# A change to a kernel

A Trainium2 kernel in raw Bass. Each change is traced through the code before it is run; then its result is given, and at the end why.

## The inputs

From the reference program:

~~~python
D_MODEL = 1024
BATCH = 1
SEQ = 1024
DEPTH = 1
MLA_HEADS = 8
MLA_NOPE = 64
MLA_ROPE = 32
MLA_V = 64
MLA_QK = MLA_NOPE + MLA_ROPE
MLA_Q_RANK = 256
MLA_KV_RANK = 128
RET_HEADS = 4
RET_DK = 64
RET_DV = 128
CHUNK = 128
Q_BLOCK = 128
D_FF = 4 * D_MODEL
ROPE_BASE = 10000.0
EPS = 1e-5
MLA_WIDTH = MLA_HEADS * MLA_V
RET_WIDTH = RET_HEADS * RET_DV
MIX_WIDTH = MLA_WIDTH + RET_WIDTH
ALPHA = (2.0 * DEPTH) ** 0.25
BETA = (8.0 * DEPTH) ** -0.25
IN_SPLITS = (MLA_Q_RANK, MLA_KV_RANK, MLA_ROPE,
             RET_HEADS * RET_DK, RET_HEADS * RET_DK, RET_WIDTH, RET_WIDTH)
IN_WIDTH = sum(IN_SPLITS)
IN_OFFSETS = tuple(int(v) for v in np.cumsum(IN_SPLITS)[:-1])
CHUNK_2 = 64
MEM_LEN = 256
EPS_2 = 1e-6
DA_HEADS = 4
DA_QK_DIM = D_MODEL // 16
DA_V_DIM = 2 * DA_QK_DIM
DA_QK_COLS = DA_HEADS * 2 * DA_QK_DIM
DA_WIDTH = DA_HEADS * DA_V_DIM
GLA_HEADS = 4
GLA_K_DIM = D_MODEL // 16
GLA_V_DIM = D_MODEL // 8
GLA_QK_COLS = GLA_HEADS * GLA_K_DIM
GLA_GATE_RANK = 16
def setup_inputs(seed=0):
    out = dict(first_inputs(seed))
    for name, value in second_inputs(seed + 1).items():
        if name != "x":
            out[name + "_2"] = value
    return out
def setup_inputs(seed=0):
    import zlib
    import numpy as np
    out = dict(_drawn_inputs(seed))
    spreads = {}
    factors = {'mla_q_norm': 8.0,
     'w_uq': 3.151,
     'mla_kv_norm': 5.114,
     'ret_gn_g': 4.909,
     'ret_gn_b': 5.673,
     'da_q_norm_2': 3.379,
     'da_k_norm_2': 3.148,
     'da_out_norm_2': 3.391,
     'gla_out_norm_2': 3.862,
     'norm_cross_2': 5.33,
     'norm_mem_2': 7.755,
     'cross_q_norm_2': 6.221,
     'cross_k_norm_2': 8.0,
     'b_group_2': 47.416,
     'b_expert_2': 33.08,
     'norm_ffn_2': 8.0}
    for name, (base, spread) in spreads.items():
        noise = np.random.default_rng([zlib.crc32(name.encode()), seed]).standard_normal(out[name].shape)
        drawn = base * np.exp(spread * noise) if base else spread * noise
        out[name] = __import__('jax').numpy.asarray(drawn.astype(out[name].dtype))
    for name, factor in factors.items():
        out[name] = (out[name] * factor).astype(out[name].dtype)
    return out
~~~

## The kernel

This version passes the check below. Parts that the changes do not touch are left out, as marked.

~~~python
import itertools
import math
from contextlib import ExitStack
import numpy as np
import concourse.bass as bass
from concourse import mybir
F32 = mybir.dt.float32
F32R = mybir.dt.float32r
I32 = mybir.dt.int32
U32 = mybir.dt.uint32
BF16 = mybir.dt.bfloat16
ALU = mybir.AluOpType
# ... lines 13 to 21 left out
SL = 4096
# ... lines 23 to 55 left out
    def __init__(self, pool, name, by=1):
        self.pool, self.by = pool, by
        self.h, self.n = pool.pop() if pool else (pool.new(name), 0)
        self.base = self.n
    def up(self):
        self.n += self.by
        return self.h
# ... lines 63 to 67 left out
    def close(self):
        assert all(h is not self.h for h, _ in self.pool)
        self.pool.append((self.h, self.n))
# ... lines 71 to 77 left out
    def wait_ge(self, h, v):
        if v > self.seen.get(id(h), 0):
            self.eng.wait_ge(h, v)
            self.seen[id(h)] = v
def program(nc, X, out, cst, scr):
    ctx = ExitStack()
    with ctx:
# ... lines 85 to 92 left out
        PS = ctx.enter_context(nc.psum_tensor("PS", [128, 8, 512], F32))
        pe, dve, act, gps, sp = nc.tensor, nc.vector, nc.scalar, nc.gpsimd, nc.sync
        P, V, A, G, S = Waits(pe), Waits(dve), Waits(act), Waits(gps), Waits(sp)
# ... lines 96 to 98 left out
        def by_dve(name):
            return Sig(v_pool, name)
        def by_act(name):
            return Sig(a_pool, name)
        def by_pool(name):
            return Sig(g_pool, name)
        def landed(name):
            return Sig(d_pool, name, 16)
        def close(*sigs):
            for s_ in sigs:
                s_.close()
        def fetched(name):
            return Sig(f_pool, name, 16)
        vs, as_, gs = by_dve("dve_step"), by_act("act_step"), by_pool("pool_step")
        area = [ExitStack(), None]
        ctx.callback(lambda: area[0].close())
        def layout(*parts, rows=None, tail=()):
            area[0].close()
            area[0] = ExitStack()
            assert sum(n for _, n, _ in parts) <= 9 * SL
            rows = [("ROWS" + parts[0][0], 2 * SL, F32)] if rows is None else rows
            new = [area[0].enter_context(nc.sbuf_tensor(nm, [128, n], ty)) for nm, n, ty in rows + list(parts) + list(tail)]
            return new[len(rows):] if len(rows) == 1 and rows[0][0] != "XR" else new
        XR, area[1], CSN = layout(("BIG", 9 * SL, F32), rows=[("XR", 2 * SL, F32)], tail=[("CSN", 768, F32)])
        def slot(i, n=1):
            if i < 2:
                return XR[:, i * SL:(i + n) * SL]
            return area[1][:, (i - 2) * SL:(i - 2 + n) * SL]
# ... lines 127 to 129 left out
        def mm(o, pairs, start=True, stop=True):
            for n, (l, r) in enumerate(pairs):
                ins = pe.matmul(o, l, r, start=(start and n == 0), stop=(stop and n == len(pairs) - 1), skip_group_check=True)
            return ins
        def mm3(o, quads, start=True):
            pairs = []
            for lh, ll, rh, rl in quads:
                pairs += [(lh, rh), (ll, rh), (lh, rl)]
            return mm(o, pairs, start)
# ... lines 139 to 151 left out
        XRES = slot(0, 2).rearrange("p (t d) -> p t d", t=8)
        XT = slot(2, 2).rearrange("p (c n) -> p c n", c=8)
        U = slot(4, 2).rearrange("p (t d) -> p t d", t=8)
        def bc(i):
            return BC[:, i * 1024:(i + 1) * 1024]
        def kmajor(s, src, off=0):
            k, n = src.shape[0] // 128, src.shape[1]
            return slot(s)[:, off:off + k * n].rearrange("p (k n) -> p k n", k=k), src.rearrange("(k p) n -> p k n", p=128)
# ... lines 160 to 163 left out
        bank = [(vs.h, 0)] * 8
# ... lines 165 to 177 left out
        ROWS = slot(10)[:, 3072:3200]
# ... lines 179 to 189 left out
        for name, src in VECS:
# ... lines 191 to 204 left out
        ce, cs = st("ce", 8), st("cs", 8)
# ... lines 206 to 327 left out
        mv = st("mv", 16).rearrange("p (t n) -> p t n", t=8)
        rst = st("rst", 8)
# ... lines 330 to 410 left out
        def dve_ln_stats(t, var):
            V.wait_ge(*vs.last)
            for h in range(2):
                dve.bn_stats(bst[:, h, :], XRES[:, t, 512 * h:512 * h + 512]).then_inc(vs.up(), 1)
            V.wait_ge(*vs.last)
            dve.bn_aggr(mv[:, t, :], bst).then_inc(var.up(), 1)
# ... lines 417 to 463 left out
        bank[0], bank[1], bank[2], bank[3] = fm_ev[13], fm_ev[14], fm_ev[15], fm_ev[16]
        bank[4], bank[5], bank[6], bank[7] = mod_row[3], mod_row[2], mod_ok[1], cols_ok[1]
# ... lines 466 to 604 left out
        bank[0], bank[1], bank[2], bank[3] = lat_cp[5], lat_cp[6], lat_cp[7], lat_cp[8]
        bank[5], bank[7] = ar_ok[2], nlam_ok[1]
# ... lines 607 to 647 left out
        def pe_ret():
            P.wait_ge(*cst2_in[1])
            for t in range(8):
                xt = [XT[:, k, 128 * t:128 * t + 128] for k in range(8)]
# ... lines 652 to 780 left out
        bank[0], bank[1], bank[2], bank[3] = rq_cp[8], rv_cp[8], r_silu[8], r_sta[8]
        bank[4], bank[5], bank[6], bank[7] = rk_ev[8], r_sc[8], r_xi[8], r_add[8]
# ... lines 783 to 850 left out
        bank[0], bank[1] = lt_ev[5], lt_ev[6]
# ... lines 852 to 855 left out
        for g in range(2):
# ... lines 857 to 887 left out
            def act_turn_heads(t):
                A.wait_ge(*m_tq[t + 1])
                act.activation(QT[0:96, :, 128 * t:128 * t + 128], h4(PS[0:96, 2, :]), ACT.Copy,
                               scale=96.0 ** -0.5).then_inc(m_qt.up(), 1)
# ... lines 892 to 1058 left out
        def piece(wr, wd, order, i):
            n, kh = divmod(i, 2)
            r0 = 128 * order[4 * kh]
            return (wr[:, 2048 * kh:2048 * kh + 2048].rearrange("p (k n) -> p k n", k=4),
                    wd[r0:r0 + 512, 512 * n:512 * n + 512].rearrange("(k p) n -> p k n", p=128))
        def row_done(t):
            return 9 + t
        def project(tag, x_mm, wd, src, scale_of, areas, first_load, pe_ready, act_ready, dve_ready, dve_evac, evac_done,
# ... lines 1067 to 1101 left out
            def pe_project():
                for m in range(8):
                    pe_turn(m)
                for k_, (n, t, kh) in enumerate(steps):
# ... lines 1106 to 1111 left out
                    rows_ = slice(128 * t, 128 * t + 128)
# ... lines 1113 to 1124 left out
            def act_project():
                act_ready()
                for m in range(16):
                    th, c = m // 8, order[m % 8]
                    A.wait_ge(*x_tr[m + 1])
                    act.activation(xh3[:, c, 512 * th:512 * th + 512], PS[:, m % 4, :], ACT.Copy,
                                   scale=scale_of(c)).then_inc(x_hi.up(), 1)
# ... lines 1132 to 1203 left out
        def wo_evac(t, n, ps):
            x = XRES[:, t, 512 * n:512 * n + 512]
            o = WPT[next(wo_k) % 2]
            dve.tensor_tensor(o, ps, GT1[:, 512 * n:512 * n + 512], ALU.mult).then_inc(vs.up(), 1)
# ... lines 1208 to 1215 stand in the diff
        HHH = FHH[:, :].rearrange("p (c n) -> p c n", c=4)
        HLL = FHL[:, :].rearrange("p (c n) -> p c n", c=4)
        QB = [CSN[:, 0:512], C("dec")]
        w1, w2 = X["w_ff1"][0], X["w_ff2"][0]
        chunks = []
# ... lines 1221 to 1228 stand in the diff
        f_tr, f1_mm, f2_mm, u_tr = by_pe("f_tr"), by_pe("f1_mm"), by_pe("f2_mm"), by_pe("u_tr")
        f_q, f_hi, f1_relu, f1_hi, fc_hi = (by_act(n) for n in ("f_q", "f_hi", "f1_relu", "f1_hi", "fc_hi"))
        f_lo, f1_lo, f2_ev, fc_lo = (by_dve(n) for n in ("f_lo", "f1_lo", "f2_ev", "fc_lo"))
        f1_sq, x1_ok, x2_p, fg_ok = by_dve("f1_sq"), by_pool("x1_ok"), by_pool("x2_p"), by_pool("fg_ok")
        fw_in = [landed(f"fw_in{i}") for i in range(2)]
        l1g_in, l1b_in, l2g_in, l2b_in = (fetched(n) for n in ("l1g_in", "l1b_in", "l2g_in", "l2b_in"))
# ... lines 1235 to 1241 stand in the diff
            g, w = divmod(i, 4)
            if w < 2:
                return f1_mm[8 * g + 2 * w + 6]
            return f2_mm[16 * g + 8 * (w - 2) + 8] if g < 7 else f2_mm[126 + w - 2 + 1]
        def sp_ff():
            for i in range(32):
                S.wait_ge(*(fc_lo[i - 1] if i >= 2 else wo_mm[20]))
                sp.dma_start(chunk(FWR, i), chunks[i].rearrange("(k p) n -> p k n", p=128)).then_inc(fw_in[i % 2].up(), 16)
# ... lines 1250 to 1291 left out
        def pe_ff():
            for g in range(8):
                for m, (cc, fb, th) in enumerate(F1):
# ... lines 1295 to 1302 left out
                    mm3(PS[:, m % 4, :], [(wh[:, k, 128 * fb:128 * fb + 128], wl[:, k, 128 * fb:128 * fb + 128],
                                           XHH[:, k, 512 * th:512 * th + 512], XLL[:, k, 512 * th:512 * th + 512])
                                          for k in range(8)]).then_inc(f1_mm.up(), 1)
                for k_, (n, t) in enumerate(f2_steps(g)):
                    ci = 4 * g + 2 + n
                    q = 16 * g + k_
                    wh, wl = chunk(FWH, ci), chunk(FWL, ci)
                    P.wait_ge(*fc_lo[ci + 1])
                    P.wait_ge(*f1_lo[8 * g + (4 if t < 4 else 8)])
# ... lines 1312 to 1330 stand in the diff
                if g == 0:
                    act_ff_turn(1, range(8))
                for m, (cc, fb, th) in enumerate(F1):
                    q = 8 * g + m
                    A.wait_ge(*f1_mm[q + 1])
# ... lines 1336 to 1343 left out
                    if g:
                        A.wait_ge(*f2_mm[16 * g])
                    act.copy(HHH[:, 2 * cc + fb, 512 * th:512 * th + 512], QB[q % 2]).then_inc(f1_hi.up(), 1)
# ... lines 1347 to 1349 left out
            for t in range(8):
                act_ln_std(t, ln2_var, ln2_std)
# ... lines 1352 to 1361 stand in the diff
        def act_rms(t, sq, ms, std):
            s_ = ss8[:, t:t + 1]
            act.activation(U[:, t, :], XRES[:, t, :], ACT.Square, accum_out=s_).then_inc(sq.up(), 1)
            A.wait_ge(*ms[t + 1])
            act.activation(s_, s_, ACT.Sqrt).then_inc(std.up(), 1)
        def x2_done(q, t):
            q.wait_ge(*(x2_v if t % 2 else x2_p)[t // 2 + 1])
# ... lines 1369 to 1377 left out
        def dve_u(t):
            V.wait_ge(*um_std[t + 1])
            dve.reciprocal(ss8[:, t:t + 1], ss8[:, t:t + 1]).then_inc(um_r.up(), 1)
# ... lines 1381 to 1388 left out
        def dve_ff():
            for g in range(8):
# ... lines 1391 to 1407 left out
                for k_, (n, t) in enumerate(f2_steps(g)):
                    x = XRES[:, t, 512 * n:512 * n + 512]
                    ps = PS[:, 4 + k_ % 4, :]
                    V.wait_ge(*f2_mm[16 * g + k_ + 1])
                    V.wait_ge(*x1_ok[t + 1])
                    if g == 0:
                        dve.scalar_tensor_tensor(out=x, in0=x, scalar=ALPHA, in1=ps, op0=ALU.mult,
                                                 op1=ALU.add).then_inc(f2_ev.up(), 1)
                    else:
                        V.wait_ge(*f2_ev[16 * (g - 1) + 16])
                        dve.tensor_tensor(x, x, ps, ALU.add).then_inc(f2_ev.up(), 1)
# ... lines 1419 to 1438 stand in the diff
            dve.tensor_tensor(XRES[:, t, :], XRES[:, t, :], bc(3), ALU.add).then_inc(x2_v.up(), 1)
        x2_mul = by_pool("x2_mul")
        def pool_gated(g, n):
# ... lines 1442 to 1444 left out
            w = chunk(FWR, i)
# ... lines 1446 to 1499 left out
        bank[3] = mod_ok[2]
# ... lines 1501 to 1512 left out
        bank[4], bank[5], bank[6], bank[7] = f2_ev[125], f2_ev[126], f2_ev[127], f2_ev[128]
        close(wo_mm, wo_ev, f_tr, f_hi, f_q, f_lo, f1_relu, f1_sq, f1_hi, f1_lo, fc_hi, ab2_ok, ln1_done, x2_mul, ln2_nb, um_r)
        close(x1_mul, ln2_var, ln2_done, ln2_std, um_sq, um_std, x1_ok, x0_ok, fg_ok)
        close(mod_mm, mod_tr, mod_row, mod_ok, mod2_tr, fm_ev, gt_in, modr_in)
# ... lines 1517 to 1530 stand in the diff
        def sp_gla():
            S.wait_ge(*fc_lo[32])
# ... lines 1533 to 1542 stand in the diff
            gps.dma_start(GW[0:16, :], X["gla_gate_w_2"][0]).then_inc(gw_in.up(), 16)
            gps.dma_start(GW[16:17, :], X["gla_gate_b_2"][0].rearrange("(a n) -> a n", a=1)).then_inc(gw_in.up(), 16)
        LA, KE, LB = bc(2)[:, 0:256], bc(2)[:, 256:512], bc(2)[:, 512:768]
        g_z, g_l, g_v, g_kt, g_pp, g_pf, g_u0, g_u1, g_g, g_o = (
            by_pe("gla_" + n) for n in ("z", "l", "v", "kt", "pp", "pf", "u0", "u1", "g", "o"))
        a_ln, a_ee, a_ep, a_en, a_el, a_vg, a_ke, a_sq, a_eg = (
            by_act("gla_" + n) for n in ("ln", "ee", "ep", "en", "el", "vg", "ke", "sq", "eg"))
        v_la, v_k4, v_k3, v_k2, v_past, v_fut, v_q1, v_at0, v_at, v_s1, v_s0, v_ss, v_sg, v_go, v_eld = (
            by_dve("gla_" + n) for n in ("la", "k4", "k3", "k2", "past", "fut", "q1", "at0", "at", "s1", "s0", "ss",
                                         "sg", "go", "eld"))
# ... lines 1553 to 1559 stand in the diff
            A.wait_ge(*v_la[t])
            act.activation(LB, PS[:, 2, 0:256], ACT.Abs).then_inc(as_.up(), 1)
            A.wait_ge(*as_.last)
            act.activation(LB, LB, ACT.Exp, scale=-1.0).then_inc(as_.up(), 1)
            A.wait_ge(*as_.last)
            act.activation(LB, LB, ACT.Ln, bias=1.0).then_inc(a_ln.up(), 1)
        def dve_gate(t):
            V.wait_ge(*a_ln[t + 1])
            V.wait_ge(*g_l[3 * t])
            dve.scalar_tensor_tensor(out=LA, in0=PS[:, 2, 0:256], scalar=0.0, in1=LB, op0=ALU.min,
                                     op1=ALU.subtract).then_inc(v_la.up(), 1)
        GQK = [(th, fb) for th in range(2) for fb in range(4)]
# ... lines 1572 to 1614 stand in the diff
            dve.tensor_copy(GR[0:16, 512 * th:512 * th + 512], PS[0:16, 4 + 2 * th, :]).then_inc(gr_ok.up(), 1)
        def dve_gla_in():
            V.wait_ge(*f2_mm[128])
# ... lines 1618 to 1647 stand in the diff
        VG = bc(1)[:, 0:512]
# ... lines 1649 to 1656 left out
            return x[64 * (h % 2):64 * (h % 2) + 64, 128 * (h // 2) + a:128 * (h // 2) + b]
# ... lines 1658 to 1721 stand in the diff
                    for hp in range(2):
# ... lines 1723 to 1731 stand in the diff
                ins.then_inc(g_kt.up(), 1)
                P.wait_ge(*v_past[t + 1])
                for freed in ((v_go[t],) if t else (bank[6], bank[7])):
                    P.wait_ge(*freed)
                for h in range(4):
                    ins = mm(of_head(h), [(head(K2, h), head(Q2, h))])
# ... lines 1738 to 1743 left out
                P.wait_ge(*a_vg[t + 1])
# ... lines 1745 to 1750 left out
                if t < 7:
# ... lines 1752 to 1760 stand in the diff
                P.wait_ge(*v_q1[t + 1])
                for h in range(4):
                    mm(of_head(h)[0:64, :], [(head(Q1, h, 0, 64), head(SS0, h))], start=False)
                P.wait_ge(*v_s1[t + 1])
                for h in range(4):
                    ins = mm(of_head(h)[64:128, :], [(head(Q1, h, 64, 128), head(SS1, h))], start=False)
# ... lines 1767 to 1772 stand in the diff
                act.activation(EE, PS[:, 5, 0:256], ACT.Exp).then_inc(a_ee.up(), 1)
                A.wait_ge(*g_pp[t])
                act.activation(EP, PS[:, 4, 0:256], ACT.Exp).then_inc(a_ep.up(), 1)
                A.wait_ge(*g_pf[t])
                act.activation(EN, PS[:, 4, 0:256], ACT.Exp, scale=-1.0).then_inc(a_en.up(), 1)
                A.wait_ge(*g_o[t])
                act.activation(EL, PS[:, 3, 0:256], ACT.Exp).then_inc(a_el.up(), 1)
                A.wait_ge(*g_v[t + 1])
                act.copy(VG, PS[:, 0, :]).then_inc(a_vg.up(), 1)
                A.wait_ge(*g_kt[t + 1])
                act.copy(KE, PS[:, 2, 0:256]).then_inc(a_ke.up(), 1)
                if t < 7:
# ... lines 1785 to 1799 stand in the diff
        def dve_gla_out(t):
            V.wait_ge(*a_sq[t + 1])
            dve.tensor_reduce(gss[:, 4 * t:4 * t + 4], h4(SQ), AX, ALU.add).then_inc(v_ss.up(), 1)
            dve_silu(SGS[t], PS[:, 1, :], a_eg[t + 1], v_sg)
            V.wait_ge(*v_sg[t + 1])
            dve.tensor_tensor(by_pair(GO[:, t, :]), by_pair(SGS[t]), in_banks(0), ALU.mult).then_inc(v_go.up(), 1)
        def dve_gla():
            V.wait_ge(*gq_a[4])
# ... lines 1808 to 1815 left out
            for t in range(8):
# ... lines 1817 to 1841 left out
                V.wait_ge(*v_s0[t])
                V.wait_ge(*g_o[t])
                dve.tensor_tensor(h2(SS1), h2(SS0), ELD[:, :, 0:1].to_broadcast([128, 2, 128]), ALU.mult).then_inc(vs.up(), 1)
                V.wait_ge(*vs.last)
                V.wait_ge(*g_u0[t + 1])
                dve.tensor_tensor(SS1, SS1, PS[:, 4, 0:256], ALU.add).then_inc(v_s1.up(), 1)
                V.wait_ge(*v_s1[t + 1])
                if t == 7:
# ... lines 1850 to 1856 stand in the diff
                V.wait_ge(*vs.last)
                V.wait_ge(*g_u1[t + 1])
                dve.tensor_tensor(SS0, SS0, PS[:, 5, 0:256], ALU.add).then_inc(v_s0.up(), 1)
# ... lines 1860 to 1871 stand in the diff
        DK = slot(3).rearrange("p (h n) -> p h n", h=4)
# ... lines 1873 to 1880 left out
        DB = (0, 2, 3, 5)
# ... lines 1882 to 1890 left out
        mem_in, ckv_in = landed("mem_in"), [landed(f"ckv_in{i}") for i in range(8)]
# ... lines 1892 to 1895 left out
        def sp_ckv(i):
            n, kh = divmod(i, 2)
# ... lines 1898 to 1920 left out
        def act_mem_turn(p):
            A.wait_ge(*mt_tr[p + 1])
            A.wait_ge(*v_go[8])
            for c in (2 * p, 2 * p + 1):
                act.activation(MEMT[0][:, c, :], PS[:, 6 + p % 2, 256 * (c % 2):256 * (c % 2) + 256], ACT.Copy,
                               scale=cols["nmem"][:, c:c + 1]).then_inc(mt_ok.up(), 1)
# ... lines 1927 to 1929 left out
            gps.tensor_copy(MEMT[1], MEMT[0]).then_inc(mt_copy.up(), 1)
# ... lines 1931 to 1937 stand in the diff
            S.wait_ge(*dw_lo[6])
# ... lines 1939 to 1948 left out
            return dn_ok[q + 1] if q < 16 else dv_ok[q - 15]
# ... lines 1950 to 1962 stand in the diff
                    pe_da_turn(DA_DONE.index(k_ - 2))
                if 39 <= k_ < 43:
                    pe_mem_turn(k_ - 39)
# ... lines 1966 to 1972 stand in the diff
        def quarters(ap):
            return ap.rearrange("p (h n) -> p h n", h=4)
        EYE_R, CHM_R = DMASK[:, 0:128], DMASK[:, 128:256]
        dmask_ok = by_act("dmask_ok")
        def act_da_mask():
            act.copy(EYE_R, C("ident")).then_inc(dmask_ok.up(), 1)
            act.copy(CHM_R, C("chm")).then_inc(dmask_ok.up(), 1)
# ... lines 1980 to 2047 left out
        bank[0], bank[2], bank[3], bank[5] = dv_ok[5], dv_ok[6], dv_ok[7], dv_ok[8]
        bank[1], bank[6], bank[7] = v_sg[8], mt_ok[6], mt_ok[8]
        bank[4] = dqk_ok[16]
# ... lines 2051 to 2096 left out
        def pe_ckv(n):
            for x in range(CK_FROM[n], CK_FROM[n + 1]):
                k, at = divmod(x, 16)
                n_, t = divmod(k, 2)
                kk, hh = divmod(at, 2)
# ... lines 2102 to 2111 left out
        def act_ckv(n):
            if n in CK_LAST:
                k = CK_LAST.index(n)
                n_, t = divmod(k, 2)
# ... lines 2116 to 2296 left out
        sp_da_back1()
        pool_ck_norm()
# ... lines 2299 to 2305 stand in the diff
        wo2_ev, uc_sq, uc_ms, uc_std, uc_ok = (by_dve("wo2_ev"), by_act("uc_sq"), by_dve("uc_ms"), by_act("uc_std"),
                                               by_dve("uc_ok"))
# ... lines 2308 to 2382 left out
        def act_ck_turn(p):
            t, dc = divmod(p, 2)
            A.wait_ge(*ck_tr[p + 1])
            act.activation(CK4[:, dc, :, 128 * t:128 * t + 128], h4(PS[:, p, :]), ACT.Copy,
                           scale=cols["ckn"][:, dc:dc + 1]).then_inc(ck_ok.up(), 1)
# ... lines 2388 to 2402 left out
        def dve_ux(m):
# ... lines 2404 to 2406 left out
            dve.scalar_tensor_tensor(out=CXL3[:, c, :], in0=PS[:, m % (4, 2)[th], :], scalar=ncr[:, c:c + 1],
                                     in1=CXH3[:, c, :].bitcast(F32), op0=ALU.mult, op1=ALU.subtract).then_inc(ux_lo.up(), 1)
        wo2_mm = by_pe("wo2_mm")
        project("wo2", wo2_mm, X["w_o_2"][0], lambda t, c: MIX2[c // 4][:, t, 128 * (c % 4):128 * (c % 4) + 128],
                         lambda c: dag if c < 4 else cols["glon"], (QXH, QXL, QWR, QWH, QWL), wo2_first, wo2_pe_ready,
                         wo2_act_ready, wo2_dve_ready, add_rows(wo2_ev), wo2_ev,
                         wo2_dve_after, wo2_act_after, wo2_pe_after, LATE_FIRST,
# ... lines 2414 to 2420 stand in the diff
            dve_cw(i)
        CQ = slot(10)[:, 0:1024]
# ... lines 2423 to 2504 left out
        def act_cross():
# ... lines 2506 to 2509 left out
            for t in range(8):
                for dc in range(2):
                    A.wait_ge(*cq_tr[2 * t + dc + 1])
                    A.wait_ge(*cs_mm[t])
                    act.activation(CQT[:, dc, :, :], h4(PS[:, 2 + dc, :]), ACT.Copy,
                                   scale=cols["cqn"][:, dc:dc + 1]).then_inc(cqt_ok.up(), 1)
# ... lines 2516 to 2569 left out
        bank[0] = bank[1] = cq_ok[8]
        bank[2], bank[3], bank[4], bank[5] = cqt_ok[15], cqt_ok[16], cp_ok[32], cp_ok[32]
        bank[6] = bank[7] = co_ok[8]
# ... lines 2573 to 2707 left out
        def sp_fetch(e, i):
            w_, j, hf = e.order[i]
            src, b = (weg, weu, wed)[w_], e.columns[j]
            if i >= NR:
                S.wait_ge(*e.w_lo[i - NR + 1])
            if b < 32:
                src = src[b]
            else:
                at = sp.value_load(OVI[0:1, b - 32:b - 31], min_val=0, max_val=31)
                src = src[bass.ds(at, 1), :, :].rearrange("a k n -> (a k) n")
# ... lines 2718 to 3189 left out
        P, V, A, G, S = outside
# ... lines 3191 to 3209 left out
~~~

## The check

Each version is built for the chip and then run in the instruction-level simulator with its race detector on. The run must end, and the outputs must be finite and agree with the reference within bounds. A version can fail by a data race, a semaphore race, a deadlock, NaN or inf, wrong values, a read of memory that it has not written, or a refusal by the build. The simulator fills memory that was never written with NaN and refuses most reads of bytes that still belong to an earlier tile.

## Change 1, to the kernel above

~~~diff
--- before.py
+++ after.py
@@ -1208,8 +1208,8 @@
             V.wait_ge(*vs.last)
             dve.scalar_tensor_tensor(out=x, in0=x, scalar=ALPHA, in1=o, op0=ALU.mult, op1=ALU.add).then_inc(wo_ev.up(), 1)
         wo_k = itertools.count()
-        FXH, FXL, FHH, FHL, FWR, FWH, FWL = layout(
-            ("FXH", 2 * SL, F32R), ("FXL", 2 * SL, F32R), ("FHH", SL, F32R), ("FHL", SL, F32R),
+        FHH, FHL, FXL, FXH, FWR, FWH, FWL = layout(
+            ("FHH", SL, F32R), ("FHL", SL, F32R), ("FXL", 2 * SL, F32R), ("FXH", 2 * SL, F32R),
             ("FWR", SL, F32), ("FWH", SL, F32R), ("FWL", SL, F32R))
         XHH = FXH[:, :].rearrange("p (c n) -> p c n", c=8)
         XLL = FXL[:, :].rearrange("p (c n) -> p c n", c=8)
@@ -1221,8 +1221,11 @@
         for g in range(8):
             chunks += [w1[:, 512 * g + 256 * cc:512 * g + 256 * cc + 256] for cc in range(2)]
             chunks += [w2[512 * g:512 * g + 512, 512 * n:512 * n + 512] for n in range(2)]
+        DXL0, DWL, DXL8, DWH, DMASK = (x[:, :] for x in layout(
+            ("DPAD0", 2 * SL, F32), ("DWL", SL, F32R), ("DPAD1", 3 * SL, F32), ("DXL8", SL, F32R), ("DPAD2", SL, F32),
+            ("DWH", SL, F32R), rows=[("DPADR", SL, F32), ("DXL0", SL, F32R)],
+            tail=[("DPADM", 512, F32), ("DMASK", 256, F32R)]) if "PAD" not in x.name)
         area[1], = layout(("BIG2", 9 * SL, F32))
-        XT = slot(2, 2).rearrange("p (c n) -> p c n", c=8)
         U = slot(4, 2).rearrange("p (t d) -> p t d", t=8)
         ss8 = st("ss8", 8)
         nm = cols["nmix"]
@@ -1235,7 +1238,47 @@
         ln2_var, ln2_done, ln2_std = by_dve("ln2_var"), by_act("ln2_done"), by_act("ln2_std")
         x1_mul, ln2_nb, x2_v, um_r = by_dve("x1_mul"), by_dve("ln2_nb"), by_dve("x2_v"), by_dve("um_r")
         nb8 = st("nb8", 8)
-        um_sq, um_std, u_ok, xt3_a = by_act("um_sq"), by_act("um_std"), by_act("u_ok"), by_act("xt3_a")
+        um_sq, um_std, u_ok = by_act("um_sq"), by_act("um_std"), by_act("u_ok")
+        def by_c(x):
+            return x.rearrange("p (c n) -> p c n", c=8)
+        def by_k(x, th):
+            return x.rearrange("p (k n) -> p k n", k=4)[:, :, 512 * th:512 * th + 512]
+        GXH = [by_c(FXH[:, 0:SL]), by_c(FWH[:, :])]
+        GXL = [by_c(FXH[:, SL:2 * SL]), by_c(DXL0)]
+        gx_hi, gx_lo = by_act("gx_hi"), by_dve("gx_lo")
+        gqk_in, gv_in, gg_in = (landed(n_) for n_ in ("gqk_in", "gv_in", "gg_in"))
+        gw_hi, gw_lo = by_act("gw_hi"), by_dve("gw_lo")
+        GRAW = [slot(8), slot(8), slot(10), slot(10), slot(4), slot(4)]
+        GLOW = [DXL8, DXL8, FWL[:, :], FWL[:, :], FXL[:, 0:SL], FXL[:, 0:SL]]
+        GHIGH = [by_k(FHH[:, :], 0), by_k(FHL[:, :], 0), by_k(FHH[:, :], 1), by_k(FHL[:, :], 1)]
+        GHIGH += [x.rearrange("p (k n) -> p k n", k=4) for x in (DXL8[:, 0:2048], DXL8[:, 2048:4096])]
+        def g_part(x, i):
+            return x[i][:, 2048 * (i % 2):2048 * (i % 2) + 2048].rearrange("p (k n) -> p k n", k=4)
+        def g_weights(m, k):
+            i = 2 * m + k // 4
+            return GHIGH[i][:, k % 4, :], g_part(GLOW, i)[:, k % 4, :]
+        def act_gcut(i, *free):
+            A.wait_ge(*(gqk_in, gv_in, gg_in)[i // 2][1])
+            for f in free:
+                A.wait_ge(*f)
+            act.copy(GHIGH[i], g_part(GRAW, i)).then_inc(gw_hi.up(), 1)
+        def dve_gcut(i):
+            V.wait_ge(*gw_hi[i + 1])
+            w = g_part(GRAW, i)
+            dve.tensor_tensor(g_part(GLOW, i), w, GHIGH[i].bitcast(F32), ALU.subtract).then_inc(gw_lo.up(), 1)
+        def act_gx(m):
+            th, c = divmod(m, 8)
+            A.wait_ge(*u_tr[m + 1])
+            if th:
+                A.wait_ge(*f2_mm[128])
+            act.activation(GXH[th][:, c, :], PS[:, c % 4, :], ACT.Copy, scale=nm[:, c:c + 1]).then_inc(gx_hi.up(), 1)
+        def dve_gx(m):
+            th, c = divmod(m, 8)
+            if th:
+                V.wait_ge(*x_out[1][4])
+            V.wait_ge(*gx_hi[m + 1])
+            dve.scalar_tensor_tensor(out=GXL[th][:, c, :], in0=PS[:, c % 4, :], scalar=nm[:, c:c + 1],
+                                     in1=GXH[th][:, c, :].bitcast(F32), op0=ALU.mult, op1=ALU.subtract).then_inc(gx_lo.up(), 1)
         def chunk(t_, i):
             return t_[:, 2048 * (i % 2):2048 * (i % 2) + 2048].rearrange("p (k n) -> p k n", k=8 if i % 4 < 2 else 4)
         def chunk_used(i):
@@ -1312,19 +1355,14 @@
                     P.wait_ge(*(f2_ev[q - 3] if q >= 4 else f_lo[13 + k_]))
                     mm3(PS[:, 4 + k_ % 4, :], [(HHH[:, k, 128 * t:128 * t + 128], HLL[:, k, 128 * t:128 * t + 128],
                                                 wh[:, k, :], wl[:, k, :]) for k in range(4)]).then_inc(f2_mm.up(), 1)
-            pe_u_turn(0)
-        def pe_u_turn(th):
+            pe_u_turn(0, range(8))
+        def pe_u_turn(th, cs):
             P.wait_ge(*u_ok[4 * th + 4])
-            for c in range(8):
-                P.wait_ge(*(u_done(8 * th + c - 3) if 8 * th + c >= 4 else f1_sq[61 + c]))
+            for c in cs:
+                P.wait_ge(*(gx_lo[8 * th + c - 3] if 8 * th + c >= 4 else f1_sq[61 + c]))
                 for u_ in range(4):
                     ins = tr(PS[:, c % 4, 128 * u_:128 * u_ + 128], U[:, 4 * th + u_, 128 * c:128 * c + 128])
                 ins.then_inc(u_tr.up(), 1)
-        def u_done(m):
-            if m <= 8:
-                return xt3_a[m]
-            return xt3_a[8 + (m - 7) // 2] if m % 2 else xt3_v[(m - 8) // 2]
-        xt3_v = by_dve("xt3_v")
         def act_ff():
             for g in range(8):
                 act_cut(4 * g + 1)
@@ -1352,10 +1390,11 @@
                 A.wait_ge(*ln2_nb[t + 1])
                 act.activation(XRES[:, t, :], XRES[:, t, :], ACT.Identity, scale=rst[:, t:t + 1],
                                bias=nb8[:, t:t + 1]).then_inc(ln2_done.up(), 1)
+                if t in (3, 4):
+                    act_gcut(t - 3, f2_mm[120])
                 if t == 5:
-                    for c in range(8):
-                        A.wait_ge(*u_tr[c + 1])
-                        act.activation(XT[:, c, 0:512], PS[:, c % 4, :], ACT.Copy, scale=nm[:, c:c + 1]).then_inc(xt3_a.up(), 1)
+                    for m in range(8):
+                        act_gx(m)
                 if t:
                     act_u(t - 1)
             act_u(7)
@@ -1419,20 +1458,29 @@
                     if g < 7 and n == 1 and t == 0:
                         dve_cut(4 * g + 4)
                     if g == 7 and n == 1:
-                        if t >= 2:
-                            dve_u(t - 2)
-                        if t and t % 2 == 0:
-                            dve_x2(t - 1)
-                        V.wait_ge(*f2_ev.last)
-                        dve_ln_stats(t, ln2_var)
-                        V.wait_ge(*ln2_std[t + 1])
-                        dve.reciprocal(rst[:, t:t + 1], rst[:, t:t + 1]).then_inc(vs.up(), 1)
-                        V.wait_ge(*vs.last)
-                        dve.scalar_tensor_tensor(out=nb8[:, t:t + 1], in0=mv[:, t, 0:1], scalar=-1.0, in1=rst[:, t:t + 1],
-                                                 op0=ALU.mult, op1=ALU.mult).then_inc(ln2_nb.up(), 1)
+                        if t < 6:
+                            dve_ln2(t)
+                        if t in (3, 4):
+                            dve_gcut(t - 3)
+            for m in range(8):
+                dve_gx(m)
+            dve_ln2(6)
+            dve_ln2(7)
             dve_u(6)
             dve_x2(7)
             dve_u(7)
+        def dve_ln2(t):
+            if t >= 2:
+                dve_u(t - 2)
+            if t and t % 2 == 0:
+                dve_x2(t - 1)
+            V.wait_ge(*f2_ev.last)
+            dve_ln_stats(t, ln2_var)
+            V.wait_ge(*ln2_std[t + 1])
+            dve.reciprocal(rst[:, t:t + 1], rst[:, t:t + 1]).then_inc(vs.up(), 1)
+            V.wait_ge(*vs.last)
+            dve.scalar_tensor_tensor(out=nb8[:, t:t + 1], in0=mv[:, t, 0:1], scalar=-1.0, in1=rst[:, t:t + 1],
+                                     op0=ALU.mult, op1=ALU.mult).then_inc(ln2_nb.up(), 1)
         def dve_x2(t):
             V.wait_ge(*x2_mul[t // 2 + 1])
             V.wait_ge(*l2b_in[1])
@@ -1517,14 +1565,16 @@
         close(*fw_in, l1g_in, l1b_in, l2g_in, l2b_in)
         close(wu_in, wk_in, gng_in, gnb_in)
         wi2 = X["w_in_2"][0]
-        WQK2, WV2, WG2 = (kmajor(s, wi2[:, a:a + 512]) for s, a in ((8, 1536), (7, 2048), (6, 2560)))
+        WQK2, WV2, WG2 = (kmajor(s, wi2[:, a:a + 512]) for s, a in ((8, 1536), (10, 2048), (4, 2560)))
         x_rows = scr[0].rearrange("(t p) d -> p t d", p=128)
         WGR = st("wgr", 128).rearrange("p (k n) -> p k n", k=8)
         GW = bc(1)[0:17, 512:768]
-        GQ = slot(9)[:, 0:2048].rearrange("p (h n) -> p h n", h=2)
-        GK = slot(10)[:, 0:2048].rearrange("p (h n) -> p h n", h=2)
+        GQ = slot(0)[:, 0:2048].rearrange("p (h n) -> p h n", h=2)
+        GK = slot(0)[:, 2048:4096].rearrange("p (h n) -> p h n", h=2)
+        WGRH, WGRL = (DMASK[:, a:a + 128].rearrange("p (k n) -> p k n", k=8) for a in (0, 128))
         GR = bc(0)[0:17, :]
-        gqk_in, gv_in, gg_in, x_out = (landed(n) for n in ("gqk_in", "gv_in", "gg_in", "x_out"))
+        x_out = [landed("x_out0"), landed("x_out1")]
+        wgr_hi, wgr_lo = by_act("wgr_hi"), by_dve("wgr_lo")
         wgr_in, gw_in = fetched("wgr_in"), fetched("gw_in")
         g_qk, g_gr = by_pe("g_qk"), by_pe("g_gr")
         gq_a, gq_v, gr_one, gr_ok = by_act("gq_a"), by_dve("gq_v"), by_dve("gr_one"), by_dve("gr_ok")
@@ -1533,10 +1583,11 @@
             sp.dma_start(*WQK2).then_inc(gqk_in.up(), 16)
             S.wait_ge(*f2_mm[128])
             sp.dma_start(*WV2).then_inc(gv_in.up(), 16)
-            sp.dma_start(*WG2).then_inc(gg_in.up(), 16)
             for t in range(8):
                 x2_done(S, t)
-                sp.dma_start(x_rows[:, t, :], XRES[:, t, :]).then_inc(x_out.up(), 16)
+                sp.dma_start(x_rows[:, t, :], XRES[:, t, :]).then_inc(x_out[t // 4].up(), 16)
+            S.wait_ge(*u_tr[8])
+            sp.dma_start(*WG2).then_inc(gg_in.up(), 16)
         def pool_gla():
             gps.dma_start(WGR, wi2[:, 3072:3088].rearrange("(k p) n -> p k n", p=128)).then_inc(wgr_in.up(), 16)
             G.wait_ge(*f2_ev[128])
@@ -1553,7 +1604,7 @@
         def pe_gate(t):
             P.wait_ge(*gw_in[2])
             P.wait_ge(*gr_ok[1 + t // 4])
-            P.wait_ge(*(a_ke[t] if t else u_done(15)))
+            P.wait_ge(*(a_ke[t] if t else gx_lo[15]))
             mm(PS[:, 2, 0:256], [(GR[:, 128 * t:128 * t + 128], GW)]).then_inc(g_z.up(), 1)
         def act_gate(t):
             A.wait_ge(*g_z[t + 1])
@@ -1572,43 +1623,51 @@
         def gq_done(n):
             return (gq_v if n % 2 else gq_a)[n // 2 + 1]
         def pe_gate_rows(th):
-            P.wait_ge(*wgr_in[1])
+            P.wait_ge(*wgr_lo[1])
             P.wait_ge(*gq_done(6 * th))
-            mm(PS[0:16, 4 + 2 * th, :], [(WGR[:, k, :], XT[:, k, 512 * th:512 * th + 512])
-                                     for k in range(8)]).then_inc(g_gr.up(), 1)
+            mm3(PS[0:16, 4 + 2 * th, :], [(WGRH[:, k, :], WGRL[:, k, :], GXH[th][:, k, :], GXL[th][:, k, :])
+                                          for k in range(8)]).then_inc(g_gr.up(), 1)
         def pe_gla_in():
-            P.wait_ge(*gqk_in[1])
             for n, (th, fb) in enumerate(GQK):
+                if n == 3:
+                    pe_u_turn(1, range(4))
                 if n == 4:
+                    pe_u_turn(1, range(4, 8))
                     pe_gate_rows(0)
-                    pe_u_turn(1)
-                    P.wait_ge(*u_done(15))
-                    P.wait_ge(*u_done(16))
                     P.wait_ge(*gr_ok[1])
                 if n == 6:
                     pe_gate(0)
-                P.wait_ge(*u_done(8))
+                P.wait_ge(*gx_lo[8 * th + 8])
                 P.wait_ge(*(gq_done(n - 4) if n >= 4 else bank[4 + fb]))
-                mm(PS[:, 4 + fb, :], [(WQK2[0][:, k, 128 * fb:128 * fb + 128], XT[:, k, 512 * th:512 * th + 512])
-                                      for k in range(8)]).then_inc(g_qk.up(), 1)
+                for kh in range(2):
+                    P.wait_ge(*gw_lo[kh + 1])
+                    cut = [[x[:, 128 * fb:128 * fb + 128] for x in g_weights(0, k)] for k in range(4 * kh, 4 * kh + 4)]
+                    ins = mm3(PS[:, 4 + fb, :], [(*cut[k], GXH[th][:, 4 * kh + k, :], GXL[th][:, 4 * kh + k, :])
+                                                 for k in range(4)], start=(kh == 0))
+                ins.then_inc(g_qk.up(), 1)
             pe_gate_rows(1)
         def gq_dst(th, fb):
             return (GQ if fb < 2 else GK)[:, fb % 2, 512 * th:512 * th + 512], 0.125 if fb < 2 else 1.0
         def act_gla_in():
             A.wait_ge(*f2_mm[128])
             A.wait_ge(*fc_lo[32])
+            A.wait_ge(*wgr_in[1])
+            act.copy(WGRH, WGR).then_inc(wgr_hi.up(), 1)
+            A.wait_ge(*x_out[0][4])
             for n, (th, fb) in enumerate(GQK):
-                if n == 4:
-                    for c in range(0, 8, 2):
-                        A.wait_ge(*u_tr[9 + c])
-                        act.activation(XT[:, c, 512:1024], PS[:, c % 4, :], ACT.Copy, scale=nm[:, c:c + 1]).then_inc(
-                            xt3_a.up(), 1)
+                if n == 3:
+                    for m in range(8, 16):
+                        act_gx(m)
                 if n % 2 == 0:
                     dst, scl = gq_dst(th, fb)
                     A.wait_ge(*g_qk[n + 1])
                     act.activation(dst, PS[:, 4 + fb, :], ACT.Copy, scale=scl).then_inc(gq_a.up(), 1)
+                if n in (0, 4):
+                    act_gcut(2 + n // 4, f2_mm[128])
                 if n == 5:
                     act_gate(0)
+            for i in (4, 5):
+                act_gcut(i, g_qk[8])
         def dve_gate_rows(th):
             V.wait_ge(*gr_one[1])
             V.wait_ge(*g_gr[th + 1])
@@ -1618,30 +1677,38 @@
             V.wait_ge(*fc_lo[32])
             V.wait_ge(*f2_ev[128])
             dve.memset(GR, 1.0).then_inc(gr_one.up(), 1)
+            V.wait_ge(*wgr_hi[1])
+            dve.tensor_tensor(WGRL, WGR, WGRH.bitcast(F32), ALU.subtract).then_inc(wgr_lo.up(), 1)
+            V.wait_ge(*x_out[0][4])
             for n, (th, fb) in enumerate(GQK):
-                if n == 4:
-                    dve_gate_rows(0)
-                    for c in range(1, 8, 2):
-                        V.wait_ge(*u_tr[9 + c])
-                        dve.tensor_scalar(XT[:, c, 512:1024], PS[:, c % 4, :], nm[:, c:c + 1], None,
-                                          ALU.mult).then_inc(xt3_v.up(), 1)
+                if n == 3:
+                    for m in range(8, 12):
+                        dve_gx(m)
                 if n % 2:
                     dst, scl = gq_dst(th, fb)
                     V.wait_ge(*g_qk[n + 1])
                     dve.tensor_scalar(dst, PS[:, 4 + fb, :], scl, None, ALU.mult).then_inc(gq_v.up(), 1)
+                if n == 3:
+                    for m in range(12, 16):
+                        dve_gx(m)
+                    dve_gate_rows(0)
+                if n in (1, 5):
+                    dve_gcut(2 + n // 4)
                 if n == 6:
                     dve_gate(0)
+            for i in (4, 5):
+                dve_gcut(i)
             dve_gate_rows(1)
         sp_gla()
         pool_gla()
         pe_gla_in()
         act_gla_in()
         dve_gla_in()
-        bank[0], bank[1], bank[2], bank[3] = xt3_a[11], xt3_v[3], xt3_a[12], xt3_v[4]
+        bank[0], bank[1], bank[2], bank[3] = gx_lo[13], gx_lo[14], gx_lo[15], gx_lo[16]
         bank[4], bank[5], bank[6], bank[7] = gq_done(4), gq_done(5), gr_ok[2], gq_done(7)
-        R6 = slot(8)
-        EL, EP, EN, EE = (R6[:, 256 * i:256 * i + 256] for i in range(4))
-        K2, K3, SS0, SS1 = (R6[:, 256 * i:256 * i + 256] for i in range(4, 8))
+        R6 = slot(2).rearrange("p (k n) -> p k n", k=4)
+        EL, EP, EN, EE = (R6[:, i // 2, 256 * (i % 2):256 * (i % 2) + 256] for i in range(4))
+        K2, K3, SS0, SS1 = (R6[:, i // 2, 256 * (i % 2):256 * (i % 2) + 256] for i in range(4, 8))
         Q1, Q2, Q3, K4 = EL, EP, EN, EE
         ELD = st("eld", 4).rearrange("p (h c) -> p h c", h=2)
         AT, SQ = bc(3)[:, 0:512], bc(3)[:, 512:1024]
@@ -1658,64 +1725,44 @@
         def of_head(h, a=0):
             return PS[:, 6 + h % 2, a + 128 * (h // 2):a + 128 * (h // 2) + 128]
         gss = st("gss", 32)
-        SGS = [slot(4)[:, 3584:4096]] * 7 + [bc(3)[:, 0:512]]
+        SGS = [CSN[:, 0:512]] * 8
         GO = slot(5).rearrange("p (t n) -> p t n", t=8)
-        DXL0, DWL, DXH, DXL, DWH, DMASK = (x[:, :] for x in layout(
-            ("DPAD0", 2 * SL, F32), ("DWL", SL, F32R), ("DPAD1", SL, F32), ("DXH", 2 * SL, F32R),
-            ("DXL", 2 * SL, F32R), ("DWH", SL, F32R),
-            rows=[("DPADR", SL, F32), ("DXL0", SL, F32R)],
-            tail=[("DPADM", 512, F32), ("DMASK", 256, F32R)]) if "PAD" not in x.name)
         DWR = slot(0)
-        DX3H = DXH.rearrange("p (c n) -> p c n", c=8)
-        DX3L = [x.rearrange("p (c n) -> p c n", c=4) for x in (DXL0, DXL[:, SL:2 * SL])]
+        DW0R, DW0L = by_k(slot(3), 0), by_k(FHL[:, :], 0)
         LATE_FIRST = (4, 5, 6, 7, 0, 1, 2, 3)
-        DX_ORDER = [(th, c) for th in range(2) for c in LATE_FIRST]
         gz_ok = by_dve("gz_ok")
         dw_in = [landed(f"dw_in{i}") for i in range(2)]
-        dw_hi, dw_lo, dx_hi, dx_lo = by_act("dw_hi"), by_dve("dw_lo"), by_act("dx_hi"), by_dve("dx_lo")
+        dw_hi, dw_lo = by_act("dw_hi"), by_dve("dw_lo")
         d_mm = by_pe("d_mm")
         def dhalf(x, i):
             return x[:, 2048 * (i % 2):2048 * (i % 2) + 2048]
         def sp_dfetch(i):
-            if i >= 2:
-                S.wait_ge(*dw_lo[i - 1])
-            else:
-                S.wait_ge(*x_out[8])
-                S.wait_ge(*u_ok[8])
-            sp.dma_start(*piece(DWR, wi2, LATE_FIRST, i)).then_inc(dw_in[i % 2].up(), 16)
+            S.wait_ge(*(g_qk[8], v_k2[8], v_q1[8], *(dw_lo[j - 1] for j in range(3, 6)))[i])
+            home, src = piece(DWR, wi2, LATE_FIRST, i)
+            sp.dma_start(home if i else DW0R, src).then_inc(dw_in[i % 2].up(), 16)
         def d_piece_used(i):
             return d_mm[16 * (i // 2) + 12 + 4 * (i % 2)]
         def act_dcut(i):
             A.wait_ge(*dw_in[i % 2][i // 2 + 1])
-            if i == 0:
-                A.wait_ge(*v_s1[8])
-            elif i == 1:
-                A.wait_ge(*v_go[7])
-            else:
-                A.wait_ge(*d_piece_used(i - 2))
-            act.copy(dhalf(DWH, i), dhalf(DWR, i)).then_inc(dw_hi.up(), 1)
+            A.wait_ge(*(g_v[8] if i < 2 else d_piece_used(i - 2)))
+            act.copy(dpart(DWH, i), dpart(DWR, i) if i else DW0R).then_inc(dw_hi.up(), 1)
         def dve_dcut(i):
             V.wait_ge(*dw_hi[i + 1])
-            if i >= 2:
-                V.wait_ge(*d_piece_used(i - 2))
-            dve.tensor_tensor(dhalf(DWL, i), dhalf(DWR, i), dhalf(DWH, i).bitcast(F32), ALU.subtract).then_inc(dw_lo.up(), 1)
-        def dx_at(k):
-            th, c = DX_ORDER[k]
-            return slice(None), c, slice(512 * th, 512 * th + 512)
-        def dx_low(k):
-            th, c = DX_ORDER[k]
-            return DX3L[c // 4][:, c % 4, 512 * th:512 * th + 512]
-        def act_dx(a, b):
-            for k in range(a, b):
-                act.copy(DX3H[dx_at(k)], XT[dx_at(k)]).then_inc(dx_hi.up(), 1)
-        def dve_dx(a, b):
-            for k in range(a, b):
-                o = dx_at(k)
-                V.wait_ge(*dx_hi[k + 1])
-                dve.tensor_tensor(dx_low(k), XT[o], DX3H[o].bitcast(F32), ALU.subtract).then_inc(dx_lo.up(), 1)
+            if i:
+                V.wait_ge(*(d_piece_used(i - 2) if i >= 2 else g_g[8]))
+            dve.tensor_tensor(dlow(i), dpart(DWR, i) if i else DW0R, dpart(DWH, i).bitcast(F32),
+                              ALU.subtract).then_inc(dw_lo.up(), 1)
+        def dpart(x, i):
+            return dhalf(x, i).rearrange("p (k n) -> p k n", k=4)
+        def dlow(i):
+            return dpart(DWL, i) if i else DW0L
+        def pe_gla_rows(bank_, t, m, done):
+            rows_ = slice(128 * (t % 4), 128 * (t % 4) + 128)
+            P.wait_ge(*gw_lo[2 * m + 2])
+            mm3(PS[:, bank_, :], [(GXH[t // 4][:, k, rows_], GXL[t // 4][:, k, rows_], *g_weights(m, k))
+                                  for k in range(8)]).then_inc(done.up(), 1)
         def pe_gla():
             for t in range(8):
-                xt = [XT[:, k, 128 * t:128 * t + 128] for k in range(8)]
                 P.wait_ge(*v_la[t + 1])
                 for k3, freed in enumerate((a_el, v_s1, v_s0)):
                     P.wait_ge(*(freed[t] if t else bank[3 + k3]))
@@ -1723,9 +1770,8 @@
                         ins = mm(PS[:, 3 + k3, 128 * hp:128 * hp + 128],
                                  [(LA[:, 128 * hp:128 * hp + 128], C("tri")[:, 128 * k3:128 * k3 + 128])])
                     ins.then_inc(g_l.up(), 1)
-                P.wait_ge(*gv_in[1])
                 P.wait_ge(*(a_vg[t] if t else bank[0]))
-                mm(PS[:, 0, :], [(xt[k], WV2[0][:, k, :]) for k in range(8)]).then_inc(g_v.up(), 1)
+                pe_gla_rows(0, t, 1, g_v)
                 P.wait_ge(*v_k4[t + 1])
                 for hp in range(2):
                     ins = tr(PS[:, 2, 128 * hp:128 * hp + 128], K4[:, 128 * hp:128 * hp + 128])
@@ -1752,9 +1798,8 @@
                     ins.then_inc(g_u1.up(), 1)
                 if t < 7:
                     pe_gate(t + 1)
-                P.wait_ge(*gg_in[1])
                 P.wait_ge(*(v_sg[t] if t else bank[1]))
-                mm(PS[:, 1, :], [(xt[k], WG2[0][:, k, :]) for k in range(8)]).then_inc(g_g.up(), 1)
+                pe_gla_rows(1, t, 2, g_g)
                 P.wait_ge(*v_at[t + 1])
                 for h in range(4):
                     mm(of_head(h), [(AT[:, 128 * h:128 * h + 128], VG[:, 128 * h:128 * h + 128])], start=(h < 2))
@@ -1767,6 +1812,7 @@
                 ins.then_inc(g_o.up(), 1)
         def act_gla():
             A.wait_ge(*gz_ok[2])
+            A.wait_ge(*g_gr[2])
             for t in range(8):
                 A.wait_ge(*g_l[3 * t + 3])
                 A.wait_ge(*g_kt[t])
@@ -1785,15 +1831,9 @@
                     act_gate(t + 1)
                 else:
                     act_dcut(0)
-                    act_dx(0, 4)
-                if t == 7:
-                    A.wait_ge(*g_g[8])
-                    act_dx(4, 8)
                 A.wait_ge(*g_o[t + 1])
                 A.wait_ge(*v_ss[t])
                 act.activation(by_pair(SQ), in_banks(0), ACT.Square).then_inc(a_sq.up(), 1)
-                if t == 7:
-                    act_dx(8, 16)
                 A.wait_ge(*g_g[t + 1])
                 A.wait_ge(*v_go[t])
                 act.activation(SGS[t], PS[:, 1, :], ACT.Exp, scale=-1.0).then_inc(a_eg.up(), 1)
@@ -1850,7 +1890,6 @@
                     V.wait_ge(*v_q1[8])
                     V.wait_ge(*v_go[7])
                     dve_dcut(0)
-                    dve_dx(0, 16)
                     break
                 V.wait_ge(*g_o[t + 1])
                 dve.tensor_tensor(h2(SS0), h2(SS1), ELD[:, :, 1:2].to_broadcast([128, 2, 128]), ALU.mult).then_inc(vs.up(), 1)
@@ -1860,12 +1899,13 @@
                 dve_gla_out(t)
         sp_dfetch(0)
         sp_dfetch(1)
+        sp_dfetch(2)
         pe_gla()
         act_gla()
         dve_gla()
         bank[0], bank[2], bank[3] = a_vg[8], a_ke[8], a_el[8]
         bank[4], bank[5] = v_s1[8], a_ee[8]
-        close(f1_mm, f2_mm, u_tr, fc_lo, g_qk, g_gr, gq_a, gq_v, gr_one, gr_ok, xt3_a, xt3_v, u_ok, x2_p, x2_v)
+        close(f1_mm, f2_mm, u_tr, fc_lo, g_qk, g_gr, gq_a, gq_v, gr_one, gr_ok, u_ok, x2_p, x2_v, gw_hi, gw_lo, gx_hi, wgr_hi, wgr_lo)
         close(g_z, g_l, g_kt, g_pp, g_pf, g_u0, g_u1, a_ln, a_ep, a_en)
         close(v_la, v_k4, v_k3, v_k2, v_past, v_fut, v_at0, v_eld, gz_ok)
         DQ = slot(2).rearrange("p (h n) -> p h n", h=4)
@@ -1931,7 +1971,7 @@
         def heads8(ap):
             return ap.rearrange("p (h n) -> p h n", h=8)
         def sp_da():
-            for i in range(2, 6):
+            for i in range(3, 6):
                 sp_dfetch(i)
             S.wait_ge(*dw_lo[5])
             sp.dma_start(MEM, X["mem_2"][0].rearrange("(t p) d -> p t d", p=128)).then_inc(mem_in.up(), 16)
@@ -1950,13 +1990,12 @@
         def pe_da():
             for k_, (n, t, kh) in enumerate(DA_STEPS):
                 q = 8 * n + t
-                hh, ll = (dhalf(x, kh).rearrange("p (k n) -> p k n", k=4) for x in (DWH, DWL))
+                hh, ll = dpart(DWH, 2 * n + kh), dlow(2 * n + kh)
                 P.wait_ge(*dw_lo[2 * n + kh + 1])
-                P.wait_ge(*dx_lo[8 * (t // 4) + 4 * kh + 4])
                 if kh == 0:
                     P.wait_ge(*(da_bank_done(q - 4) if q >= 4 else bank[DB[q]]))
-                rows_ = slice(128 * t, 128 * t + 128)
-                mm3(PS[:, DB[t % 4], :], [(DX3H[:, c, rows_], DX3L[c // 4][:, c % 4, rows_], hh[:, k, :], ll[:, k, :])
+                rows_ = slice(128 * (t % 4), 128 * (t % 4) + 128)
+                mm3(PS[:, DB[t % 4], :], [(GXH[t // 4][:, c, rows_], GXL[t // 4][:, c, rows_], hh[:, k, :], ll[:, k, :])
                                           for k, c in enumerate(LATE_FIRST[4 * kh:4 * kh + 4])],
                     start=(kh == 0)).then_inc(d_mm.up(), 1)
                 if k_ - 2 in DA_DONE[:16]:
@@ -1966,7 +2005,6 @@
         def act_da_turn(q):
             n, t = divmod(q, 8)
             A.wait_ge(*d_tr[q + 1])
-            A.wait_ge(*dx_lo[16])
             A.wait_ge(*daq8_ok[1])
             act.activation((DQ, DK)[n][:, :, 128 * t:128 * t + 128], quarters(PS[:, 4, :]), ACT.Copy,
                            scale=(daq8, cols["dak"])[n]).then_inc(dqk_ok.up(), 1)
@@ -2299,7 +2337,7 @@
         bank[0] = bank[1] = bank[2] = bank[3] = da_e[2 * NI]
         bank[4], bank[5], bank[6], bank[7] = da_pt0[NI], da_pt1.last, da_ev[NI], ck_ev[8]
         close(d_tr, dsq_ok, dstd_ok, dqk_ok, dv_ok, gstd_ok, dms_ok, dn_ok, gms_ok, grs_ok)
-        close(g_v, g_g, g_o, a_el, a_vg, a_ke, v_q1, v_at, v_s1, v_s0, v_sg, v_go, dw_hi, dx_hi, dw_lo, dx_lo)
+        close(g_v, g_g, g_o, a_el, a_vg, a_ke, v_q1, v_at, v_s1, v_s0, v_sg, v_go, dw_hi, gx_lo, dw_lo)
         close(a_ee, a_eg, a_sq, v_ss)
         close(dmask_ok, daq8_ok, da_r, da_s, da_t0, da_t1, da_sq, da_b, da_c)
         MIX2 = [DO, GO]
@@ -2414,7 +2452,7 @@
                          begun=(wo2_w, wo2_whi, wo2_wok, QW0, wo2_dve_middle))
         close(da_o, da_e, da_pt0, da_pt1, da_ev, don_ok, gon_ok, dag_ok, mem_sq, mem_std, d_mm, dos_std, dos_ok)
         close(uc_sq, uc_ms, uc_std)
-        close(gqk_in, gv_in, gg_in, x_out, wgr_in, gw_in, *dw_in, mem_in)
+        close(gqk_in, gv_in, gg_in, *x_out, wgr_in, gw_in, *dw_in, mem_in)
         sp_cross()
         for i in range(4):
             act_cw(i)
~~~

### Trace

1. Hunks in order.
 - FF layout reordered: FHH slot 2, FHL slot 3, FXL slots 4-5, FXH slots 6-7; FWR, FWH, FWL stay in 8, 9, 10.
 - The D layout moves up: DXL0 slot 1, DWL 4, DXL8 8, DWH 10, DMASK = CSN columns 512-767.
 - `GXH`, `GXL`, `GRAW`, `GLOW`, `GHIGH` with `act_gcut`, `dve_gcut`, `act_gx`, `dve_gx`; new semaphores gx_hi, gx_lo, gw_hi, gw_lo.
 - `pe_u_turn(th, cs)`, banks 0-3, now freed by gx_lo.
 - `act_ff` and `dve_ff`: gcut at t = 3, 4, gx 0-7, `dve_ln2` split out.
 - WV2 to slot 10, WG2 to slot 4, GQ and GK to slot 0; x_out split in two.
 - wgr is cut into DMASK; the gate rows and q/k products use mm3.
 - R6 to slot 2, SGS to CSN 0-511, piece 0 of the D weights to slot 3, new waits in `sp_dfetch`, `act_dcut`, `dve_dcut`.
 - `sp_dfetch(2)` is called before `pe_gla()`; `sp_da` starts at 3.
 - `pe_da` reads GXH and GXL; the closes follow.

2. Layout sums. D parts are 2+1+3+1+1+1 = 9 SL and rows are 2 SL, so the assert holds and the slots are as listed.

3. Does the early cut overwrite live hidden activations? `act_gcut(t - 3, f2_mm[120])` writes columns 0-511 of each k of FHH or FHL, that is tokens 0-511. In group 7, `chunk_used` gives f2_mm[127] and f2_mm[128] as the last uses of the two n halves, so n alternates at least inside the last t. Likely f2_mm[113..120] are t = 0..3, both n. f2_mm[120] then frees exactly those columns.

4. Group 7 cycles. At t = 3 ACT does ln2_done, then gcut 0, then `act_u(2)`; DVE does `dve_ln2(3)`, then `dve_gcut(0)` on gw_hi[1]. ACT needs only gqk_in, loaded after fc_lo[32], and f2_mm[120], which DVE has already consumed. At t = 5 `act_gx` waits u_tr, which needs u_ok[4] from `act_u(3)` and so um work in `dve_ln2(5)`, run inside the loop. c = 4 waits gx_lo[1], which DVE produces after its t = 6, 7 evacuations; those need only f2_mm. No cycle shows.

5. Transpose banks. For index m PE waits gx_lo[m-3], meaning index m-4 is finished in the same bank; m = 8 waits gx_lo[5]. `dve_gx` waits gx_hi[m+1], so ACT and DVE read a bank one after the other.

6. Homes of GXH and GXL. Slots 6 and 7 are rewritten after u_tr, which PE issues behind all f1 and f2 products; the Trainium skill (TensorE) states that matmuls complete in program order. Slot 9 waits f2_mm[128]. Slot 1 (XRES rows 4-7) waits `x_out[1][4]`, and gx_hi[9] follows u_ok[8], so ACT has read those rows. GQ and GK in slot 0 wait `x_out[0][4]`.

7. `pe_gla_in`. n = 3: u_tr[9..12], then g_qk[4]. n = 4: u_tr[13..16] need gx_lo[9..12], which DVE emits at its n = 3 before waiting g_qk[4]. ACT emits gx 8-15 there too. Gate rows 0 use bank 4 after gq_a[1]; `gr_ok[1]` comes after gx 12-15. The loop runs through.

8. Weight cuts. Raw and low share slots 8, 10 and 4, so the DVE subtraction is in place, element by element, after gw_hi. WG2 enters slot 4 after u_tr[8], when U rows 0-3 are read. High parts 4, 5 enter slot 8 after g_qk[8]. R6 uses lower column halves of slot 2, the q/k high part; DVE itself waited g_qk[8] at n = 7, and ACT did so before gcut 4. V high keeps the upper halves. DMASK holds WGRH until g_gr[2], which `act_gla` awaits.

9. D weights, memory. Piece 0 enters slot 3 lower columns after g_qk[8]. Piece 1 enters slot 0 columns 2048-4095 (GK) after v_k2[8]; piece 2 enters columns 0-2047 (GQ) after v_q1[8]. The lines that read GQ and GK are left out. DWH waits g_v[8], and low piece 1 waits g_g[8]. DK overwrites slot 3 only in n = 1 turns, past d_mm[12].

10. D weights, semaphores. Can two loads be in flight on one semaphore? `.then_inc(dw_in[i % 2].up(), 16)` puts pieces 0 and 2 both on dw_in[0]. ACT takes piece 0 with `A.wait_ge(*dw_in[i % 2][i // 2 + 1])`, base + 16. Previously piece 2 waited dw_lo[1], which follows that ACT wait. Now SP waits `v_q1[8]` for i = 2.

11. Does v_q1[8] follow ACT's wait for piece 0? ACT reaches `act_dcut(0)` at t = 7 after a_ke[8]. What ACT produces after it is dw_hi[1], a_sq[8] and a_eg[8]. dw_hi[1] is consumed by `dve_dcut(0)`, placed behind `V.wait_ge(*v_q1[8])`. a_sq[8] needs g_o[8], and PE issues that behind `P.wait_ge(*v_q1[t + 1])`. a_eg[8] follows a_sq[8] on ACT. None can precede v_q1[8], so the hidden DVE lines cannot supply the order without a deadlock.

12. Does the queue order it? SP waits on no dw_in value between pieces 0 and 2. The Trainium skill (DMA) says the engines of a DMA finish independently and that two DMAs in flight on one semaphore can fill each other's count: base + 16 may be some increments of piece 0 and some of piece 2. So ACT may copy slot 3 with piece 0 partly absent. In practice piece 0 is issued seven chunks earlier, so values would probably be right, but nothing orders it. The split of x_out into two semaphores avoids this very pattern for `x_out[0][4]`.

13. Pieces 3-5: i = 3 waits dw_lo[2], so piece 1 was consumed; i = 4 waits dw_lo[3], i = 5 dw_lo[4]. Only the pair 0 and 2 is exposed.

14. Weighing. The memory homes, banks and cycles close on the printed lines, apart from the hidden GQ and GK reads. The open fault is the wait for piece 0 on dw_in[0], which increments of piece 2 can also meet because SP issues it after v_q1[8] alone. The absence of order holds on every schedule, so a semaphore race report is the forecast.

Verdict before the run: it fails with a semaphore race (chance of passing: 22 in 100).

### Result

The version failed with a semaphore race.

~~~text
SemaphoreRace: SP (I-10645) increments semaphore 154:ab_in0 from 336 to 352 and is not ordered after Activation (I-11612)'s wait for it >= 336, which can be met by SP (I-10641) (incremented it to 336) and also by this update: on hardware the wait may pass after either.
~~~

## Trying a fix

Steps 10 to 12 found this fault. The increment from 336 to 352 is piece 2 on `dw_in[0]` (semaphore 154, reused under the name ab_in0), I-10641 is piece 0, and I-11612 is the wait in `act_dcut(0)`. SP must see piece 0 landed before it issues piece 2.

~~~diff
--- before.py
+++ after.py
@@ -1739,4 +1739,6 @@
         def sp_dfetch(i):
             S.wait_ge(*(g_qk[8], v_k2[8], v_q1[8], *(dw_lo[j - 1] for j in range(3, 6)))[i])
+            if i == 2:
+                S.wait_ge(*dw_in[0][1])
             home, src = piece(DWR, wi2, LATE_FIRST, i)
             sp.dma_start(home if i else DW0R, src).then_inc(dw_in[i % 2].up(), 16)
~~~

With the wait, piece 2's increments are ordered after the full count of piece 0, so they cannot help to meet Activation's wait for 336. Piece 0 needs only `g_qk[8]` and its own transfer, so SP cannot deadlock there, and no semaphore or memory is added. Pieces 3 to 5 already follow their cuts. The remaining risk is a second fault hidden by this one, for example in the left-out reads of GQ and GK or the home of MEM. Chance of passing: 74 in 100.

The patched version passed the check.

The pass confirms that SP's wait before piece 2 closes the race and that no second fault shows in the simulator; the patched version was not run on a chip. The patch cures the fault. The try's "SP must see piece 0 landed" is too strong: piece 2 could instead be ordered after ACT's wait. What is given up is the overlap of piece 2's transfer with piece 0's; ACT's copy of piece 0 may still run beside it.

## Why change 1 failed

An increment that a wait did not count is safe when it is ordered after that wait or after the increments counted; `v_q1[8]` gave neither. The hardware reason is on the Trainium skill's DMA page. Before the change, `dw_lo[1]` followed `dw_hi[1]` and so ACT's wait. A chip could copy an incomplete piece 0; with piece 0 issued much earlier, wrong data may be rare.

The trace in hindsight. Steps 10 and 12 decided it. Step 11 is false in "None can precede v_q1[8]": `dw_hi[1]` needs only `dw_in`, `g_v[8]` and ACT's earlier work, and PE issues its `g_v[8]` and `g_kt[8]` products before `P.wait_ge(*v_q1[t + 1])`, so it may come first. Hence "the hidden DVE lines cannot supply the order without a deadlock" was not proved. The lines that raise `v_q1` are left out; the message settles that they give no order. Step 3 inferred the order of `f2_steps`, which is not printed. Step 9 left the reads of GQ and GK open; the patched version's pass, with the same homes, closes that doubt for the simulator.

To carry over. When a change issues a DMA earlier by replacing its wait, check that the new wait still follows the consumer's wait on the previous DMA that shares its semaphore, or that DMA's full count, not merely that the destination bytes are free.
